# A change to a kernel

A Trainium2 kernel in raw Bass. Each change is traced through the code before it is run; then its result is given, and at the end why.

## The inputs

From the reference program:

~~~python
D_MODEL = 2048
BATCH = 1
SEQ = 1024
DEPTH = 1
DEC_BATCH = 1
DEC_SEQ = 64
PAST_LEN = 512
CHUNK = 64
HEAD_DIM = 64
N_HEADS_A = D_MODEL // (2 * HEAD_DIM)
N_KV_A = 2
G_A = N_HEADS_A // N_KV_A
WINDOW = 128
WINDOW_CHUNKS = WINDOW // CHUNK
N_HEADS_B = D_MODEL // (2 * HEAD_DIM)
N_KV_B = 2
G_B = N_HEADS_B // N_KV_B
N_IDX_HEADS = 8
IDX_DIM = 64
TOPK_MAX = 256
QUERY_BLOCK = 128
NUM_BUCKETS = 32
MAX_DISTANCE = 128
WIDTH_A = N_HEADS_A * HEAD_DIM
WIDTH_B = N_HEADS_B * HEAD_DIM
D_MIX = WIDTH_A + WIDTH_B
IN_SIZES = (WIDTH_A, N_KV_A * HEAD_DIM, N_KV_A * HEAD_DIM, WIDTH_A,
            WIDTH_B, N_KV_B * HEAD_DIM, N_KV_B * HEAD_DIM, WIDTH_B,
            N_IDX_HEADS * IDX_DIM, IDX_DIM, N_IDX_HEADS)
N_IN = sum(IN_SIZES)
ALPHA = (2.0 * DEPTH) ** 0.25
BETA = (8.0 * DEPTH) ** -0.25
LN_EPS = 1e-5
kernel_name = "hymba_swa_sink_dsa_streaming_step"
_drawn_inputs = setup_inputs
def setup_inputs(seed: int = 0) -> dict:
    key = jax.random.key(seed)
    ks = jax.random.split(key, 17)
    f32 = jnp.float32
    n = jax.random.normal
    win = min(WINDOW, PAST_LEN)
    return {
        'x_prompt': n(ks[0], (BATCH, SEQ, D_MODEL), f32),
        'x_sample': n(ks[1], (DEC_BATCH, DEC_SEQ, D_MODEL), f32),
        'cache_a_k': n(ks[2], (DEPTH, DEC_BATCH, win, N_KV_A, HEAD_DIM), f32),
        'cache_a_v': n(ks[3], (DEPTH, DEC_BATCH, win, N_KV_A, HEAD_DIM), f32),
        'cache_b_k': n(ks[4], (DEPTH, DEC_BATCH, PAST_LEN, N_KV_B, HEAD_DIM), f32),
        'cache_b_v': n(ks[5], (DEPTH, DEC_BATCH, PAST_LEN, N_KV_B, HEAD_DIM), f32),
        'cache_b_kidx': n(ks[6], (DEPTH, DEC_BATCH, PAST_LEN, IDX_DIM), f32),
        'c_prompt': n(ks[7], (BATCH, D_MODEL), f32),
        'c_sample': n(ks[8], (DEC_BATCH, D_MODEL), f32),
        'w_in': n(ks[9], (DEPTH, D_MODEL, N_IN), f32) * D_MODEL ** -0.5,
        'w_out': n(ks[10], (DEPTH, D_MIX, D_MODEL), f32) * (D_MIX ** -0.5 * BETA),
        'sink_a': 0.5 * n(ks[11], (DEPTH, N_HEADS_A), f32),
        'w_ada': n(ks[12], (DEPTH, D_MODEL, 3 * D_MODEL), f32) * (0.5 * D_MODEL ** -0.5),
        'b_ada': 0.02 * n(ks[13], (DEPTH, 3 * D_MODEL), f32),
        'ln_g': 1.0 + 0.02 * n(ks[14], (DEPTH, D_MODEL), f32),
        'ln_b': 0.02 * n(ks[15], (DEPTH, D_MODEL), f32),
        'rel_bias': 0.2 * n(ks[16], (NUM_BUCKETS, N_HEADS_A + N_HEADS_B), f32),
    }
def setup_inputs(seed=0):
    import zlib
    import numpy as np
    out = dict(_drawn_inputs(seed))
    spreads = {}
    factors = {'cache_a_k': 8.0,
     'cache_a_v': 8.0,
     'cache_b_k': 7.13,
     'cache_b_v': 5.862,
     'cache_b_kidx': 6.795,
     'sink_a': 58.73,
     'ln_g': 7.732,
     'ln_b': 7.648,
     'rel_bias': 8.0}
    for name, (base, spread) in spreads.items():
        noise = np.random.default_rng([zlib.crc32(name.encode()), seed]).standard_normal(out[name].shape)
        drawn = base * np.exp(spread * noise) if base else spread * noise
        out[name] = __import__('jax').numpy.asarray(drawn.astype(out[name].dtype))
    for name, factor in factors.items():
        out[name] = (out[name] * factor).astype(out[name].dtype)
    return out
~~~

## The kernel

This version passes the check below. Parts that the changes do not touch are left out, as marked.

~~~python
from contextlib import ExitStack
import concourse.bass as bass
from concourse import mybir
F32 = mybir.dt.float32
F32R = mybir.dt.float32r
BF16 = mybir.dt.bfloat16
ALU = mybir.AluOpType
ACT = mybir.ActivationFunctionType
AX_X = mybir.AxisListType.X
ds = bass.ds
P = 128
D = 2048
KT = D // P
PROMPT, SAMPLE = 1024, 64
TOK = PROMPT + SAMPLE
NTILE = PROMPT // P + 1
PAST = 512
WIN = 128
HD = 64
CHUNK = 64
IDX_HEADS = 8
TOPK_P, TOPK_S = 256, (PAST + SAMPLE) // 4
ALPHA = 2.0 ** 0.25
EPS = 1e-5
MASKED = -1e30
TAKEN = -3e38
QA, KA, VA, GA, QB, KB, VB, GB, QI, KI, N_IN = 0, 1024, 1152, 1280, 2304, 3328, 3456, 3584, 4608, 5120, 5192
TCH = [(0, 364), (364, 728), (728, 1088)]
WCH = 4
RAW, SPLIT = 4, 2
Y_GROUPS = [range(0, 5), range(5, NTILE)]
Y_BANKS = [[(0, 1), (2, 3), (4,)], [(5, 6), (7,), (8,)]]
YC = 256
YN = D // YC
YK = 2
YG = KT // YK
REL0, NREL = -255, 384
def tile_rows(t):
    return P if t < NTILE - 1 else SAMPLE
def idx_keys(t):
    return P * (t + 1) if t < NTILE - 1 else PAST + SAMPLE
IDX_TILES = list(range(2, NTILE))
SC_OFF, at = {}, 0
# ... lines 44 to 46 left out
SC_COLS = at
MK_OFF, at = {}, 0
# ... lines 49 to 51 left out
MK_COLS = at
IDX_PIECES = [(t, k, min(k + 512, idx_keys(t))) for t in IDX_TILES for k in range(0, idx_keys(t), 512)]
class Count:
    def __init__(self, ctx, nc, name, credit=0):
        self.sem, self.credit = ctx.enter_context(nc.semaphore(name)), credit
    def at(self, n):
        return n + self.credit
class Group:
    def __init__(self, name):
        self.a = name == "a"
        self.cache = WIN if self.a else PAST
        self.keys = PROMPT + self.cache + SAMPLE
        self.blocks = self.keys // P + 1
        self.s_slots = 3 if self.a else 2
        self.p_slots = 6 if self.a else 3
        self.t_lag, self.v_lag = (4, 5) if self.a else (3, 3)
        self.gate_lag = self.v_lag + 2 if self.a else 6
        self.pt_slots = 2
        self.units = [(pp, t, h) for pp in range(2) for t in range(NTILE) for h in range(2)]
        self.pieces = []
        for u, (_, t, _) in enumerate(self.units):
            b = self.block_list(t)
            cut = [b] if self.a else ([b[:4], b[4:]] if len(b) > 4 else [b])
            self.pieces += [(u, c) for c in cut]
    def span(self, t):
        if t == NTILE - 1:
            return PROMPT, self.keys
        return (max(0, P * (t - 1)) if self.a else 0), P * (t + 1)
    def block_list(self, t):
        lo, hi = self.span(t)
        return list(range(lo // P, (hi + P - 1) // P))
    def block_rows(self, b):
        return CHUNK if b == self.blocks - 1 else P
    def near(self, t):
        lo, hi = self.span(t)
        if t == NTILE - 1:
            return hi - lo - 192, hi - lo, 0, 192
        n = min(256, hi - lo)
        return hi - lo - n, hi - lo, 256 - n, 256
def program(nc, io, outs, upto=4):
    ctx = ExitStack()
    with ctx:
        build(nc, ctx, io, outs, upto)
def build(nc, ctx, io, outs, upto):
    def sb(name, shape, dt=F32, where=ctx):
        return where.enter_context(nc.sbuf_tensor(name, shape, dt))
    def sem(name):
        return ctx.enter_context(nc.semaphore(name))
    counts = []
    def count(name, credit=0):
        counts.append(Count(ctx, nc, name, credit))
        return counts[-1]
    lines_d = nc.dram_tensor("bias_lines", (2, 16, NREL), F32, kind="Internal").ap()
    tabs_d = nc.dram_tensor("bias_tables", (32, P, 256), F32, kind="Internal").ap()
    z_d = nc.dram_tensor("z_transposed", (4, 1024, TOK), F32, kind="Internal").ap()
    kta_d = nc.dram_tensor("keys_a_transposed", (P, PROMPT + WIN + SAMPLE), F32, kind="Internal").ap()
    ktb_d = nc.dram_tensor("keys_b_transposed", (P, PROMPT + PAST + SAMPLE), F32, kind="Internal").ap()
    va_d = nc.dram_tensor("values_a", (PROMPT, P), F32, kind="Internal").ap()
    gate_d = nc.dram_tensor("gate_rows", (2, D), F32, kind="Internal").ap()
# ... lines 111 to 141 left out
    psum = ctx.enter_context(nc.psum_tensor("psum", [P, 8, 512], F32))
# ... lines 143 to 152 left out
    def chained():
        chain[0] += 1
        return chain[0]
# ... lines 156 to 169 left out
    idx = sb("indexer", [P, 3648])
# ... lines 171 to 175 left out
    gpart = sb("gate_part", [2, 4, 256], where=s2)
# ... lines 177 to 180 left out
    masks = idx[:, 0:MK_COLS // 2].bitcast(BF16)
    cache_in = stage[:, 0:896]
    kv_out = stage[:, 896:2048].rearrange("p (t c) -> p t c", t=NTILE)
    gate_ring = [stage[:, 1024 * i:1024 * i + 1024].rearrange("p (k n) -> p k n", k=4) for i in range(2)]
    s3 = ExitStack()
    over_stage = sb("over_stage", [P, 2048], where=s3)
    gT = over_stage[:, 0:TOK]
    mix = over_stage[:, TOK:TOK + 2 * P].rearrange("p (i n) -> p i n", i=2)
    over_zev = sb("over_z_evacuated", [P, 2 * TOK], where=s3)
    kz = sb("keys_transposed", [P, 2, 1600], where=s3)
    q_early = sb("q_transposed", [P, TOK], where=s3)
    tabs_early = sb("bias_tables_sb", [P, 2, 256], where=s3)
    qT = [q_early[:, :], over_zev[:, 0:TOK]]
    tabs = [tabs_early[:, :, :], over_zev[:, TOK:TOK + 512].rearrange("p (h c) -> p h c", h=2)]
    stat = sb("softmax_stats", [P, 6, 8], where=s3)
    s3.close()
    v_sb = idx[:, 2592:2592 + 13 * HD].rearrange("p (b d) -> p b d", d=HD)
    halves = [raw[:, i, :] for i in range(4)] + [p_more[:, 512 * i:512 * i + 512] for i in range(2)]
    pslot = [halves, [raw[:, 0:2, :].rearrange("p a b -> p (a b)"), raw[:, 2:4, :].rearrange("p a b -> p (a b)"), p_more[:, :]]]
    s4 = ExitStack()
    y_first = sb("y_rows", [P, 5, D], where=s4)
    lnst = sb("ln_stats", [P, 4, 5], where=s4)
    s4.close()
    at = [0]
    def of_idx(n):
        at[0] += n
        return idx[:, at[0] - n:at[0]]
# ... lines 208 to 214 left out
    def y_rows(g, i):
        if g == 0:
            return y_first[:, i, :].rearrange("p (k n) -> p k n", n=P)
        return plain[:, 0, :, P * i:P * i + P]
# ... lines 219 to 240 left out
    kv_stored = count("kv_stored")
    gw_loaded = [count(f"gw_loaded{s}") for s in range(2)]
    gw_used = count("gw_used", 2)
    g_copied = count("g_copied", 1)
    g_sum = count("g_sum")
    g_stored = count("g_stored")
    g_free = count("g_free", 1)
# ... lines 248 to 250 left out
    HEAD = [(KI, 72)] + [(QI + P * i, P) for i in range(4)] + [(KA, P), (VA, P), (KB, P), (VB, P)]
    NH = len(HEAD)
    LOOP = [QA, GA, QB, GB]
    NM = NH + 8 * len(LOOP)
    def logit_units(pair):
        return [("logit", pair, h, t, a, b) for t, a, b in IDX_PIECES for h in range(2)]
    def token_units(m, tiles):
        return [("token", m, tiles[i:i + 4]) for i in range(0, len(tiles), 4)]
    SMALL = {0: [("cache_ki",), ("cache_bk",), ("cache_ak",)],
# ... lines 260 to 263 left out
    def small_after(m, ch):
        u = SMALL.get(m, [])
        if m == NH:
            return u
        n = (len(u) + WCH - 1) // WCH
        return u[n * ch:n * ch + n]
    def bank(i):
        return psum[:, i, :]
    def z_bank(m, c):
        return bank(3 * (m % 2) + c)
    def small_bank(n):
        return bank(6 + n % 2)
    groups = [Group("a"), Group("b")]
    S3 = []
    for g, n in zip(groups, "ab"):
        names = {}
        for k, credit in dict(kv_loaded=0, q_loaded0=0, q_loaded1=0, tab_loaded0=0, tab_loaded1=0, g_loaded=0,
                              tab_masked=0, s_ready=19, near_added=0, max_ready=19, shifted=6, exp_done=0,
                              rden_ready=0, normed=0, t_ready=6, pt_ready=2, pv_done=2,
                              gated=2, mix_lo=2).items():
            names[k] = count(f"{n}_{k}", credit)
        S3.append(names)
    y_done = count("y_done", 1)
    y_read = count("y_read", 10)
    y_added = count("y_added", 1)
    gate_loaded = count("gate_loaded")
# ... lines 290 to 294 left out
    def y_tile(g, n, i):
        return n * len(Y_GROUPS[g]) + (YN * len(Y_GROUPS[0]) * g + i + 1)
    GATE_LOADS = [16 * (g + 1 + 1 + len(tiles)) for g, tiles in enumerate(Y_GROUPS)]
    Z_STORES = 16
    KT_STORES = 6
    KV_STORES = 11
    kt_stored = count("kt_stored")
    SMALL_UNITS = sum(len(v) for v in SMALL.values())
    W2 = 3 * NM
    def pieces_before(g, u):
        if u < 0:
            return -sum(1 for v, _ in g.pieces if v >= len(g.units) + u)
        return sum(1 for v, _ in g.pieces if v < u)
    def s_psum(g, u):
        if g.a:
            return bank(u % 3)
        return psum[:, 2 * (u % 2):2 * (u % 2) + 2, :].rearrange("p b n -> p (b n)")
    def row_of(ap, offset, n):
        return bass.AP(ap.tensor, offset, [[0, P], [1, n]])
    def flat(ap):
        return ap.rearrange("p a n -> p (a n)")
    block = ctx.enter_context(nc.Block())
    @block.sync
    def _(sp):
# ... lines 319 to 328 left out
        with sp.Fori(0, 4) as j:
            for k in range(KT):
                sp.wait_ge(ada_used.sem, ada_used.at(j * KT + (k + 1 - 4)))
                sp.dma_start(ada[:, k % 4, :, :], w_ada[:, k, 0:2, ds(j * 512, 512)]).then_inc(ada_loaded[k % 4].sem, 16)
                if k == 3:
                    sp.wait_ge(xT_ready.sem, xT_ready.at(j * 4))
                    sp.dma_start(xb[:, 0:8, :], x_p[:, :, ds(j * 512, 512)]).then_inc(x_loaded.sem, 16)
                    sp.dma_start(xb[0:SAMPLE, 8, :], x_s[:, ds(j * 512, 512)]).then_inc(x_loaded.sem, 16)
        def load_w(m, ch, col, width):
            sp.wait_ge(lo_ready.sem, lo_ready.at(m * WCH + (ch + 1 - RAW)))
            sp.dma_start(raw3[ch][:, :, 0:width], w_in[:, WCH * ch:WCH * ch + WCH, ds(col, width)])\
              .then_inc(raw_loaded[ch].sem, 16)
# ... lines 341 to 344 left out
                sp.wait_ge(ada_used.sem, ada_used.at(4 * KT))
                sp.wait_ge(xT_ready.sem, xT_ready.at(16))
                sp.wait_ge(hl_ready.sem, hl_ready.at(16))
                sp.dma_start(cache_in[:, 0:256].rearrange("p (b d) -> p b d", d=HD), cache_ki.rearrange("(b p) d -> p b d", p=P)).then_inc(cache_loaded.sem, 16)
                sp.dma_start(cache_in[:, 256:768].rearrange("p (b d) -> p b d", d=P), cache_bk.rearrange("(b p) d -> p b d", p=P)).then_inc(cache_loaded.sem, 16)
                sp.dma_start(cache_in[:, 768:896], cache_ak).then_inc(cache_loaded.sem, 16)
        sp.wait_ge(kv_stored.sem, kv_stored.at(16 * KV_STORES))
        with sp.Fori(0, 8) as r:
            for b, col in enumerate(LOOP):
                for ch in range(WCH):
                    load_w(r * 4 + (NH + b), ch, r * P + col, P)
                sp.wait_ge(gw_used.sem, gw_used.at(r * 4 + (b + 1 - 2)))
                sp.dma_start(gate_ring[b % 2], w_ada[:, 4 * b:4 * b + 4, 2, ds(r * 256, 256)]).then_inc(gw_loaded[b % 2].sem, 16)
        if upto < 3:
            return
        sp.wait_ge(zs[0].sem, zs[0].at(16 * (Z_STORES - 1)))
        sp.wait_ge(kt_stored.sem, kt_stored.at(16 * KT_STORES))
        sp.wait_ge(tabs_stored.sem, tabs_stored.at(16))
        sp.wait_ge(mask_ready.sem, mask_ready.at(1))
        for gi, g in enumerate(groups):
# ... lines 365 to 369 left out
            if gi:
                sp.wait_ge(S3[0]["pv_done"].sem, S3[0]["pv_done"].at(4 * len(groups[0].pieces)))
                sp.wait_ge(S3[0]["gated"].sem, S3[0]["gated"].at(72))
            with sp.Fori(0, 2) as kv:
                sp.wait_ge(s["pv_done"].sem, s["pv_done"].at(kv * (2 * len(g.pieces))))
                for half in range(2):
                    sp.dma_start(kz[64 * half:64 * half + 64, half, 0:g.keys], kt_src[ds(kv * 64, 64), :]).then_inc(s["kv_loaded"].sem, 16)
                sp.dma_start(v_sb[:, 0:8, :], v_src.rearrange("(b p) d -> p b d", p=P)[:, :, ds(kv * 64, 64)]).then_inc(s["kv_loaded"].sem, 16)
                sp.dma_start(v_sb[:, 8:8 + nc_b, :], vc_src.rearrange("(b p) d -> p b d", p=P)[:, :, ds(kv * 64, 64)]).then_inc(s["kv_loaded"].sem, 16)
                sp.dma_start(v_sb[0:64, 8 + nc_b, :], vn_src[:, ds(kv * 64, 64)]).then_inc(s["kv_loaded"].sem, 16)
                with sp.Fori(0, 2) as jj:
                    body = kv * 2 + jj
                    for pp in range(2):
                        pair = body * 2 + pp
                        sp.wait_ge(s["s_ready"].sem, s["s_ready"].at(body * 36 + 18 * (pp - 1)))
                        sp.dma_start(qT[pp], z_d[2 * gi, ds(pair * P, P), :]).then_inc(s[f"q_loaded{pp}"].sem, 16)
                        sp.wait_ge(s["max_ready"].sem, s["max_ready"].at(body * 36 + 18 * (pp - 1)))
                        sp.dma_start(tabs[pp], tabs_d[ds(pair * 2 + 16 * gi, 2)].rearrange("h p c -> p h c")).then_inc(s[f"tab_loaded{pp}"].sem, 16)
                        sp.wait_ge(s["gated"].sem, s["gated"].at(body * 18 + 9 * pp))
                        if g.a and pp == 0:
                            sp.wait_ge(gw_used.sem, gw_used.at(32))
                            for z in zs:
                                sp.wait_ge(z.sem, z.at(16 * Z_STORES))
                        sp.dma_start(gT[:, :], z_d[2 * gi + 1, ds(pair * P, P), :]).then_inc(s["g_loaded"].sem, 16)
        if upto < 4:
            return
        sp.wait_ge(S3[1]["pv_done"].sem, S3[1]["pv_done"].at(4 * len(groups[1].pieces)))
        sp.wait_ge(S3[1]["mix_lo"].sem, S3[1]["mix_lo"].at(72))
        sp.wait_ge(g_stored.sem, g_stored.at(16 * 8))
        for g, tiles in enumerate(Y_GROUPS):
            with sp.Fori(0, YN // 2) as n2:
                for nn in range(2):
                    n = n2 * 2 + nn
                    c = n + YN * g
                    for k in range(YG):
                        sp.wait_ge(lo_ready.sem, lo_ready.at(c * YG + (k + NM * WCH + 1 - RAW)))
                        sp.dma_start(raw[:, k % RAW, :].rearrange("p (k n) -> p k n", k=YK),
                                     w_out[:, YK * k:YK * k + YK, ds(n * YC, YC)]).then_inc(raw_loaded[k % RAW].sem, 16)
                        if k == RAW:
                            sp.wait_ge(y_added.sem, y_added.at(y_tile(g, n - 1, len(tiles) - 1)))
                            for w in range(g + 1):
                                sp.dma_start(gatec[:, w, :], row_of(gate_d, n * YC + w * D, YC)).then_inc(gate_loaded.sem, 16)
                            sp.dma_start(b_gate, row_of(io["b_ada"], n * YC + 2 * D, YC)).then_inc(gate_loaded.sem, 16)
                            full = [t for t in tiles if t < NTILE - 1]
                            for i, t in enumerate(full):
                                sp.dma_start(xres[:, i, :, :], x_p[:, t, ds(n * YC, YC)].rearrange("p (k n) -> p k n", n=P)).then_inc(gate_loaded.sem, 16)
                            if g:
                                sp.dma_start(xres[0:SAMPLE, len(full), :, :], x_s[:, ds(n * YC, YC)].rearrange("p (k n) -> p k n", n=P)).then_inc(gate_loaded.sem, 16)
            if g == 0:
                sp.wait_ge(y_done.sem, y_done.at(3 * YN))
# ... lines 420 to 422 left out
    def _(act):
# ... lines 424 to 426 left out
        with act.Fori(0, 4) as j:
            act.wait_ge(mod_ready.sem, mod_ready.at(j + 1))
            for dt in range(4):
# ... lines 430 to 432 left out
                XT = psum[:, 3 * (dt % 2):3 * (dt % 2) + 3, :].rearrange("p b n -> p (b n)")
# ... lines 434 to 436 left out
                ins.then_inc(hf_ready.sem, 1)
        def hi_of(m, ch, width=P):
            act.wait_ge(raw_loaded[ch].sem, raw_loaded[ch].at(m * 16 + 16))
            if ch == 1:
                act.wait_ge(z_done.sem, z_done.at(m * 3))
            else:
                act.wait_ge(w_used.sem, w_used.at(m * 3 + (0, 0, 1, 2)[ch]))
            act.activation(whi[:, ch % SPLIT, :].rearrange("p (k n) -> p k n", k=WCH)[:, :, 0:width],
                           raw3[ch][:, :, 0:width], ACT.Copy).then_inc(hi_ready.sem, 1)
# ... lines 446 to 448 left out
        def small_unit(u):
            n = ln[0]
            ln[0] += 1
            B = small_bank(n)
# ... lines 453 to 488 left out
            elif u[0] == "token":
# ... lines 490 to 500 left out
                if ts[-1] == 8:
# ... lines 502 to 507 left out
                    if po is not None:
                        act.dma_start(po.rearrange("(t p) d -> p t d", p=P), kv_out[:, 0:8, :]).then_inc(kv_stored.sem, 16)
                    act.dma_start(so, kv_out[0:64, 8, :]).then_inc(kv_stored.sem, 16)
        def z_chunks(m, parity, dst, scale=1.0, func=ACT.Copy):
            for c, (a, b) in enumerate(TCH):
                act.wait_ge(z_done.sem, z_done.at(m * 3 + (c + 1)))
                ins = act.activation(dst[:, a:b], bank(3 * parity + c)[:, 0:b - a], func, scale=scale)
            ins.then_inc(z_read.sem, 1)
        hi_of(0, 0, 72)
        for m, (col, width) in enumerate(HEAD):
# ... lines 518 to 526 left out
            if m == 0:
                for c, (a, b) in enumerate(TCH):
                    act.wait_ge(z_done.sem, z_done.at(c + 1))
                    Z = bank(c)
# ... lines 531 to 537 left out
            else:
                if m == 1:
                    act.wait_ge(kt_stored.sem, kt_stored.at(32))
                if m in (3, 4):
                    act.wait_ge(l_done.sem, l_done.at(6 + 24 * (m - 2)))
# ... lines 543 to 546 left out
                if m == 7:
                    act.wait_ge(l_done.sem, l_done.at(6 + 24 * 4 + 1))
                    act.wait_ge(kt_stored.sem, kt_stored.at(32 + 32))
                if m == 8:
                    act.wait_ge(l_done.sem, l_done.at(6 + 24 * 4 + 1 + 3))
                z_chunks(m, parity, zev[:, parity, :])
                if m in (5, 7):
                    act.wait_ge(z_read.sem, z_read.at(m + 1))
                    dst = kta_d if m == 5 else ktb_d
                    act.dma_start(dst[:, 0:PROMPT], zev[:, parity, 0:PROMPT]).then_inc(kt_stored.sem, 16)
                    act.dma_start(dst[:, dst.shape[1] - SAMPLE:dst.shape[1]], zev[:, parity, PROMPT:TOK]).then_inc(kt_stored.sem, 16)
        for u in small_after(NH, 0):
            small_unit(u)
        act.wait_ge(kt_stored.sem, kt_stored.at(16 * KT_STORES))
        def main_tiles(r, last=False):
            for b, col in enumerate(LOOP):
                m = r * 4 + (NH + b)
                parity = (NH + b) % 2
                for ch in range(1, WCH):
                    hi_of(m, ch)
                if b < 3 or not last:
                    hi_of(m + 1, 0)
                if b == 3:
                    act.wait_ge(gw_used.sem, gw_used.at(r * 4 + 4))
                    act.wait_ge(g_free.sem, g_free.at(r))
                    for i in range(4):
                        ins = act.activation(gpart[:, i, :], bank(6)[32 * i:32 * i + 2, 0:256], ACT.Copy)
                    ins.then_inc(g_copied.sem, 1)
                act.wait_ge(zs[parity].sem, zs[parity].at((r * 2 + b // 2) * 16))
                is_q = col in (QA, QB)
                z_chunks(m, parity, zev[:, parity, :], HD ** -0.5 if is_q else 1.0, ACT.Copy if is_q else ACT.Silu)
                act.wait_ge(z_read.sem, z_read.at(m + 1))
                act.dma_start(z_d[b, ds(r * P, P), :], zev[:, parity, :]).then_inc(zs[parity].sem, 16)
        hi_of(NH, 0)
        with act.Fori(0, 7) as r:
            main_tiles(r)
        main_tiles(7, last=True)
        if upto < 3:
            act.wait_ge(kv_stored.sem, kv_stored.at(16 * KV_STORES))
            return
        for gi, g in enumerate(groups):
            s = S3[gi]
            NP = len(g.pieces)
            if gi:
                act.wait_ge(S3[0]["pv_done"].sem, S3[0]["pv_done"].at(4 * len(groups[0].pieces)))
            with act.Fori(0, 4) as body:
                def exp(u):
                    pp, t, h = g.units[u]
                    r, n = tile_rows(t), g.span(t)[1] - g.span(t)[0] + g.a
                    st = stat[0:r, u % 6, :]
                    act.wait_ge(s["shifted"].sem, s["shifted"].at(body * 36 + (u + 1)))
                    pa = pslot[gi][u % g.p_slots][0:r, 0:n]
                    act.activation(pa, pa, ACT.Exp, bias=st[:, 1:2], accum_out=st[:, 2:3]).then_inc(s["exp_done"].sem, 1)
                def copy_T(k):
# ... lines 601 to 605 left out
                    T = bank(4 + k % 2)
# ... lines 607 to 621 left out
        def hi_out(g, n, k):
            c = n + YN * g
            act.wait_ge(raw_loaded[k % RAW].sem, raw_loaded[k % RAW].at(c * (16 * YG // RAW) + (16 * (k // RAW + 1) + 16 * NM)))
            if k == 1:
                act.wait_ge(y_done.sem, y_done.at(c * 3))
            else:
                act.wait_ge(w_used.sem, w_used.at(c * (YG - 1) + (W2 + max(k - 1, 0))))
            act.activation(whi[:, k % SPLIT, :], raw[:, k % RAW, :], ACT.Copy).then_inc(hi_ready.sem, 1)
        def std(g):
            act.wait_ge(ln_var.sem, ln_var.at(g + 1))
            act.activation(lnst[:, 2, :], lnst[:, 1, :], ACT.Sqrt).then_inc(ln_std.sem, 1)
        def store_y(g):
            for i, t in enumerate(Y_GROUPS[g]):
                r = tile_rows(t)
                act.wait_ge(ln_done.sem, ln_done.at(t + 1))
                act.dma_start((y_p[P * t:P * t + P, :] if t < 8 else y_s).rearrange("p (k n) -> p k n", n=P), y_rows(g, i)[0:r])\
                   .then_inc(y_stored.sem, 16)
# ... lines 639 to 651 left out
        store_y(1)
        act.wait_ge(y_stored.sem, y_stored.at(16 * NTILE))
        act.wait_ge(kv_stored.sem, kv_stored.at(16 * KV_STORES))
    @block.gpsimd
    def _(pool):
        pool.wait_ge(lines_ready.sem, lines_ready.at(1))
        pool.dma_start(lines_d.rearrange("g h n -> h g n"), line[:, :, :]).then_inc(lines_stored.sem, 16)
        pool.wait_ge(lines_stored.sem, lines_stored.at(16))
        pool.dma_start(tabs_d, bass.AP(lines_d.tensor, 127, [[NREL, 32], [-1, P], [1, 256]])).then_inc(tabs_stored.sem, 16)
        with pool.Fori(0, 4) as j:
            for dt in range(4):
                n = j * 4 + dt
                pool.wait_ge(hh_ready.sem, hh_ready.at(n + 1))
                k = j * 4 + dt
                pool.tensor_tensor(hl[:, ds(k, 1), :].rearrange("p a n -> p (a n)"), hf[:, dt % 2, :],
                                   hh[:, ds(k, 1), :].rearrange("p a n -> p (a n)").bitcast(F32), ALU.subtract).then_inc(hl_ready.sem, 1)
        def lo_of(m, ch, width=P):
            pool.wait_ge(hi_ready.sem, hi_ready.at(m * WCH + (ch + 1)))
            v = lambda w: w[:, ch % SPLIT, :].rearrange("p (k n) -> p k n", k=WCH)[:, :, 0:width]
            pool.tensor_tensor(v(wlo), raw3[ch][:, :, 0:width], v(whi).bitcast(F32), ALU.subtract).then_inc(lo_ready.sem, 1)
        for m, (col, width) in enumerate(HEAD):
            for ch in range(WCH):
                lo_of(m, ch, width)
        with pool.Fori(0, 8) as r:
            for b in range(4):
                for ch in range(WCH):
                    lo_of(r * 4 + (NH + b), ch)
            pool.wait_ge(g_copied.sem, g_copied.at(r + 1))
            for i in range(3):
                pool.tensor_tensor(gpart[:, 0, :], gpart[:, 0, :], gpart[:, i + 1, :], ALU.add).then_inc(g_sum.sem, 1)
                pool.wait_ge(g_sum.sem, g_sum.at(r * 3 + (i + 1)))
            pool.dma_start(gate_d[:, ds(r * 256, 256)], gpart[:, 0, :]).then_inc(g_stored.sem, 16)
            pool.wait_ge(g_stored.sem, g_stored.at(r * 16 + 16))
            pool.sem_inc(g_free.sem, 1)
        if upto < 3:
            return
        for gi, g in enumerate(groups):
            s = S3[gi]
            with pool.Fori(0, 4) as body:
                def norm(u):
                    pp, t, h = g.units[u]
                    r, n = tile_rows(t), g.span(t)[1] - g.span(t)[0]
                    pool.wait_ge(s["rden_ready"].sem, s["rden_ready"].at(body * 36 + (u + 1)))
                    pool.sem_inc(waits_apart.sem, 1)
                    pa = pslot[gi][u % g.p_slots][0:r, 0:n]
                    pool.tensor_scalar(pa, pa, stat[0:r, u % 6, 5:6], 1.0, ALU.mult, ALU.mult).then_inc(s["normed"].sem, 1)
                def mix_lo(i):
                    pp, t = i // NTILE, i % NTILE
                    r = tile_rows(t)
                    pool.wait_ge(s["gated"].sem, s["gated"].at(body * 18 + (i + 1)))
                    kt_ = body * 2 + (pp + 8 * gi)
                    sl = lambda w: w[:, ds(kt_, 1), P * t:P * t + r].rearrange("p a n -> p (a n)")
                    pool.tensor_tensor(sl(hl), mix[:, i % 2, 0:r], sl(hh).bitcast(F32), ALU.subtract).then_inc(s["mix_lo"].sem, 1)
                for step in range(36 + g.gate_lag):
                    if step < 36:
# ... lines 707 to 712 left out
        with pool.Fori(0, YN * len(Y_GROUPS)) as c:
            for k in range(YG):
                pool.wait_ge(hi_ready.sem, hi_ready.at(c * YG + (k + NM * WCH + 1)))
                pool.tensor_tensor(wlo[:, k % SPLIT, :], raw[:, k % RAW, :], whi[:, k % SPLIT, :].bitcast(F32), ALU.subtract).then_inc(lo_ready.sem, 1)
    @block.vector
    def _(dve):
        dve.wait_ge(small_T.sem, small_T.at(1))
        dve.tensor_copy(cT[:, :], bank(0)[:, 0:32]).then_inc(small_c.sem, 1)
        dve.wait_ge(small_T.sem, small_T.at(2))
        dve.tensor_copy(b_col[:, :], bank(1)[:, 0:48]).then_inc(small_c.sem, 1)
        dve.wait_ge(small_T.sem, small_T.at(3))
        dve.tensor_copy(line[:, 0, :], bank(2)[0:16, 0:NREL])
        dve.tensor_copy(line[:, 1, 0:1], bank(3)[0:16, 0:1]).then_inc(dve_chain.sem, 1)
        dve.wait_ge(dve_chain.sem, chained())
        dve.tensor_scalar(line[:, 1, 1:NREL], bank(3)[0:16, 1:NREL], line[:, 1, 0:1], None, ALU.subtract)
# ... lines 728 to 733 left out
        with dve.Fori(0, 4) as j:
# ... lines 735 to 741 left out
            MT = bank(7)[:, 0:16].rearrange("p (e w) -> p e w", w=2)
# ... lines 743 to 756 left out
        for pair in range(4):
# ... lines 758 to 802 left out
        dve.memset(kz[0:64, 1, :], 0.0).then_inc(k_zeroed.sem, 1)
        dve.wait_ge(lo_ready.sem, lo_ready.at(NM * WCH))
        dve.wait_ge(mask_ready.sem, mask_ready.at(1))
        for gi, g in enumerate(groups):
            s = S3[gi]
            NP = len(g.pieces)
            if gi:
                dve.wait_ge(S3[0]["t_ready"].sem, S3[0]["t_ready"].at(4 * len(groups[0].pieces)))
                dve.wait_ge(S3[0]["mix_lo"].sem, S3[0]["mix_lo"].at(72))
            with dve.Fori(0, 4) as body:
                def shift(u):
                    pp, t, h = g.units[u]
                    r = tile_rows(t)
                    lo, hi = g.span(t)
                    nlo, nhi, tlo, thi = g.near(t)
                    n = hi - lo
                    st = stat[0:r, u % 6, :]
                    if t == 0 and h == 0:
                        dve.wait_ge(s[f"tab_loaded{pp}"].sem, s[f"tab_loaded{pp}"].at(body * 16 + 16))
                        if g.a:
                            dve.memset(tabs[pp][0:64, :, 192:256], MASKED)
                            dve.memset(tabs[pp][64:128, :, 0:64], MASKED).then_inc(s["tab_masked"].sem, 1)
                            dve.wait_ge(s["tab_masked"].sem, s["tab_masked"].at(body * 2 + (pp + 1)))
                    dve.wait_ge(s["s_ready"].sem, s["s_ready"].at(body * 36 + (u + 1)))
                    S = s_psum(g, u)[0:r, 0:n]
# ... lines 828 to 833 left out
                    if g.a:
                        dve.tensor_tensor_reduce(pa, S, tab, 1.0, -3e38, ALU.add, ALU.max, st[:, 0:1]).then_inc(s["max_ready"].sem, 1)
                        head = body * 4 + (2 * pp + h)
                        dve.tensor_copy(pslot[gi][u % g.p_slots][0:r, n:n + 1], sinkb[0:r, ds(head, 1)])
# ... lines 838 to 840 left out
                    else:
                        dve.tensor_tensor(S[:, nlo:nhi], S[:, nlo:nhi], tab, ALU.add).then_inc(s["near_added"].sem, 1)
                        dve.wait_ge(s["near_added"].sem, s["near_added"].at(body * 36 + (u + 1)))
                        dve.sem_inc(waits_apart.sem, 1)
                        mk = masks[0:r, MK_OFF[t]:MK_OFF[t] + n]
                        dve.tensor_tensor_reduce(pa, S, mk, 1.0, -3e38, ALU.add, ALU.max, st[:, 0:1]).then_inc(s["max_ready"].sem, 1)
                        dve.wait_ge(s["max_ready"].sem, s["max_ready"].at(body * 36 + (u + 1)))
                        dve.tensor_scalar(st[:, 1:2], st[:, 0:1], -1.0, None, ALU.mult).then_inc(s["shifted"].sem, 1)
                def denominator(u):
                    _, t, _ = g.units[u]
                    r = tile_rows(t)
                    st = stat[0:r, u % 6, :]
                    dve.wait_ge(s["exp_done"].sem, s["exp_done"].at(body * 36 + (u + 1)))
                    dve.reciprocal(st[:, 5:6], st[:, 2:3]).then_inc(s["rden_ready"].sem, 1)
                def gate(i):
                    pp, t = i // NTILE, i % NTILE
                    r = tile_rows(t)
                    if t == 0:
                        dve.wait_ge(s["g_loaded"].sem, s["g_loaded"].at(body * 32 + 16 * (pp + 1)))
                    dve.wait_ge(s["pv_done"].sem, s["pv_done"].at(body * NP + pieces_before(g, 2 * i + 2)))
                    dve.wait_ge(s["mix_lo"].sem, s["mix_lo"].at(body * 18 + (i + 1 - 2)))
                    kt_ = body * 2 + (pp + 8 * gi)
                    O, G = bank(6 + i % 2)[:, 0:r], gT[:, P * t:P * t + r]
                    dve.tensor_tensor(mix[:, i % 2, 0:r], O, G, ALU.mult)
                    dve.tensor_tensor(hh[:, ds(kt_, 1), P * t:P * t + r].rearrange("p a n -> p (a n)"), O, G, ALU.mult).then_inc(s["gated"].sem, 1)
                for step in range(36 + g.gate_lag):
                    if step < 36:
                        shift(step)
                    if 1 <= step <= 36:
# ... lines 870 to 873 left out
        if upto < 4:
            return
        dve.wait_ge(S3[1]["mix_lo"].sem, S3[1]["mix_lo"].at(72))
        dve.wait_ge(S3[1]["t_ready"].sem, S3[1]["t_ready"].at(4 * len(groups[1].pieces)))
        dve.memset(lnst[:, 1, :], 1.0).then_inc(dve_chain.sem, 1)
        dve.wait_ge(dve_chain.sem, chained())
        for g, tiles in enumerate(Y_GROUPS):
            base4 = chain[0]
            with dve.Fori(0, YN // 2) as n2:
                for nn in range(2):
# ... lines 884 to 889 left out
                    for i, t in enumerate(tiles):
# ... lines 891 to 893 left out
                        Y = bank(3 * nn + b)[0:r, YC * e:YC * e + YC].rearrange("p (k n) -> p k n", n=P)
# ... lines 895 to 927 left out
    def _(pe):
# ... lines 929 to 932 left out
        for gi in range(2):
# ... lines 934 to 964 left out
        def products(m, parity, ch, width=P):
# ... lines 966 to 968 left out
            for k in range(WCH):
                kt_ = WCH * ch + k
                w = lambda x: x[:, ch % SPLIT, P * k:P * k + width]
                for c, (a, b) in enumerate(TCH):
                    Z = bank(3 * parity + c)[0:width, 0:b - a]
# ... lines 974 to 981 left out
        def small_unit(u):
            n = ln[0]
            ln[0] += 1
            B = small_bank(n)
            pe.wait_ge(l_read.sem, l_read.at(n + 1 - 2))
            if u[0] == "cache_ki":
                pe.wait_ge(cache_loaded.sem, cache_loaded.at(48))
                for b in range(4):
                    ins = pe.transpose(B[0:64, P * b:P * b + P], cache_in[:, HD * b:HD * b + HD], ident[:, :])
            elif u[0] == "cache_bk":
                for b in range(4):
                    ins = pe.transpose(B[:, P * b:P * b + P], cache_in[:, 256 + P * b:384 + P * b], ident[:, :])
            elif u[0] == "cache_ak":
                ins = pe.transpose(B[:, 0:P], cache_in[:, 768:896], ident[:, :])
            elif u[0] == "wi":
                pe.wait_ge(z_read.sem, z_read.at(1))
                for t in range(NTILE):
                    r = tile_rows(t)
                    ins = pe.matmul(B[0:r, 8 * t:8 * t + 8], wi_rows[64:72, P * t:P * t + r], ident[64:72, 64:72], start=True, stop=True)
            elif u[0] == "ki":
                for i, t in enumerate(u[1]):
                    r = tile_rows(t)
                    src = kidup[0:64, P * t:P * t + r] if t < 8 else kidup[0:64, 1536:1600]
                    ins = pe.transpose(B[0:r, 64 * i:64 * i + 64], src, ident[0:64, 0:64])
            elif u[0] == "logit":
                _, pair, h, t, a, b = u
                pe.wait_ge(z_read.sem, z_read.at(pair + 2))
                r = tile_rows(t)
                ko = 0 if t < NTILE - 1 else PROMPT
                q = zev[64 * h:64 * h + 64, (pair + 1) % 2, P * t:P * t + r]
                ins = pe.matmul(B[0:r, 0:b - a], q, kidup[64 * h:64 * h + 64, ko + a:ko + b], start=True, stop=True)
            elif u[0] == "token":
                _, m, ts = u
                pe.wait_ge(z_read.sem, z_read.at(m + 1))
                for i, t in enumerate(ts):
                    r = tile_rows(t)
                    ins = pe.transpose(B[0:r, P * i:P * i + P], zev[:, m % 2, P * t:P * t + r], ident[:, :])
            ins.then_inc(l_done.sem, 1)
# ... lines 1020 to 1026 left out
        pe.wait_ge(l_read.sem, l_read.at(sum(len(v) for v in SMALL.values())))
        with pe.Fori(0, 8) as r:
            for b in range(4):
                m = r * 4 + (NH + b)
                for ch in range(WCH):
                    products(m, (NH + b) % 2, ch)
                    if ch == 1:
                        pe.wait_ge(gw_loaded[b % 2].sem, gw_loaded[b % 2].at(r * 32 + 16 * (b // 2 + 1)))
                        if b == 0:
                            pe.wait_ge(g_copied.sem, g_copied.at(r))
                        for i in range(4):
                            ins = pe.matmul(bank(6)[32 * i:32 * i + 2, 0:256], cTv[:, 4 * b + i, :], gate_ring[b % 2][:, i, :],
# ... lines 1039 to 1042 left out
        for gi, g in enumerate(groups):
            s = S3[gi]
            NP = len(g.pieces)
            if gi:
                pe.wait_ge(S3[0]["max_ready"].sem, S3[0]["max_ready"].at(4 * 36))
                pe.wait_ge(S3[0]["gated"].sem, S3[0]["gated"].at(4 * 18))
            else:
                pe.wait_ge(z_read.sem, z_read.at(NM))
                pe.wait_ge(g_copied.sem, g_copied.at(8))
                pe.wait_ge(k_zeroed.sem, k_zeroed.at(1))
            with pe.Fori(0, 4) as body:
                def q_k(u):
                    pp, t, h = g.units[u]
                    r = tile_rows(t)
                    lo, hi = g.span(t)
                    if t == 0 and h == 0:
                        pe.wait_ge(s[f"q_loaded{pp}"].sem, s[f"q_loaded{pp}"].at(body * 16 + 16))
                        if pp == 0:
                            pe.wait_ge(s["kv_loaded"].sem, s["kv_loaded"].at((body // 2) * 80 + 80))
                    pe.wait_ge(s["max_ready"].sem, s["max_ready"].at(body * 36 + (u + 1 - g.s_slots)))
                    if r < P:
                        pe.sem_inc(waits_apart.sem, 1)
                    S = s_psum(g, u)
# ... lines 1066 to 1069 left out
                def transposes(k):
# ... lines 1071 to 1077 left out
                    T = bank(4 + k % 2)
# ... lines 1079 to 1082 left out
                        ins = pe.transpose(T[0:n, r * i:r * i + r], pslot[gi][u % g.p_slots][0:r, a:a + n], ident[0:r, 0:r])
                    ins.then_inc(s["t_ready"].sem, 1)
                def p_v(k):
                    u, blocks = g.pieces[k]
                    pp, t, h = g.units[u]
                    r = tile_rows(t)
                    i_t = NTILE * pp + t
                    bl = g.block_list(t)
                    if h == 0 and blocks[0] == bl[0]:
                        pe.wait_ge(s["gated"].sem, s["gated"].at(body * 18 + (i_t + 1 - 2)))
                    pe.wait_ge(s["pt_ready"].sem, s["pt_ready"].at(body * NP + (k + 1)))
                    if r < P:
                        pe.sem_inc(waits_apart.sem, 1)
                    O = bank(6 + i_t % 2)[64 * h:64 * h + 64, 0:r]
# ... lines 1097 to 1110 left out
        if upto < 4:
            return
        pe.wait_ge(S3[1]["mix_lo"].sem, S3[1]["mix_lo"].at(72))
        pe.wait_ge(S3[1]["max_ready"].sem, S3[1]["max_ready"].at(4 * 36))
        for g, tiles in enumerate(Y_GROUPS):
            with pe.Fori(0, YN // 2) as n2:
                for nn in range(2):
                    n = n2 * 2 + nn
                    for k in range(KT):
                        q, part = k // YK, YC * (k % YK)
                        if k % YK == 0:
                            pe.wait_ge(lo_ready.sem, lo_ready.at((n + YN * g) * YG + (q + NM * WCH + 1)))
                        w_hi, w_lo = (w[:, q % SPLIT, part:part + YC] for w in (whi, wlo))
                        for b, pair in enumerate(Y_BANKS[g]):
                            if k == 0:
                                pe.wait_ge(y_read.sem, y_read.at(y_tile(g, n - 2, pair[-1] - tiles[0])))
                            Yb = bank(3 * nn + b)
                            for e, t in enumerate(pair):
                                r = tile_rows(t)
                                tok = slice(P * t, P * t + r)
                                Y = Yb[0:r, YC * e:YC * e + YC]
# ... lines 1132 to 1140 left out
_INS = ["x_prompt", "x_sample", "cache_a_k", "cache_a_v", "cache_b_k", "cache_b_v", "cache_b_kidx", "c_prompt",
        "c_sample", "w_in", "w_out", "sink_a", "w_ada", "b_ada", "ln_g", "ln_b", "rel_bias"]
_OUTS = [(1, 1024, 2048), (1, 64, 2048),
         (1, 1, 128, 2, 64), (1, 1, 128, 2, 64), (1, 1, 1024, 2, 64), (1, 1, 1024, 2, 64), (1, 1, 1024, 64),
         (1, 1, 64, 2, 64), (1, 1, 64, 2, 64), (1, 1, 64, 2, 64), (1, 1, 64, 2, 64), (1, 1, 64, 64)]
def _bucket(rel):
    n = abs(rel)
    b = n if n < 8 else min(8 + max(k for k in range(16) if n * n >= 64 * 2 ** k), 15)
    return b + (16 if rel > 0 else 0)
def kernel(**inputs):
# ... lines 1151 to 1156 left out
    def give(name, a):
        arrays[f"in_{name}_dram"] = a
        args[name] = nc.dram_tensor(f"in_{name}_dram", a.shape, _mybir.dt.from_np(a.dtype), kind="ExternalInput").ap()
# ... lines 1160 to 1166 left out
    outs = [nc.dram_tensor(f"out_{i}_dram", s, F32, kind="ExternalOutput").ap() for i, s in enumerate(_OUTS)]
# ... lines 1168 to 1171 left out
~~~

## The check

Each version is built for the chip and then run in the instruction-level simulator with its race detector on. The run must end, and the outputs must be finite and agree with the reference within bounds. A version can fail by a data race, a semaphore race, a deadlock, NaN or inf, wrong values, a read of memory that it has not written, or a refusal by the build. The simulator fills memory that was never written with NaN and refuses most reads of bytes that still belong to an earlier tile.

## Change 1, to the kernel above

~~~diff
--- before.py
+++ after.py
@@ -63,11 +63,12 @@
         self.keys = PROMPT + self.cache + SAMPLE
         self.blocks = self.keys // P + 1
         self.s_slots = 3 if self.a else 2
+        self.order = list(range(NTILE)) if self.a else [7, 0, 6, 1, 5, 2, 4, 3, 8]
         self.p_slots = 6 if self.a else 3
         self.t_lag, self.v_lag = (4, 5) if self.a else (3, 3)
         self.gate_lag = self.v_lag + 2 if self.a else 6
         self.pt_slots = 2
-        self.units = [(pp, t, h) for pp in range(2) for t in range(NTILE) for h in range(2)]
+        self.units = [(pp, t, h) for pp in range(2) for t in self.order for h in range(2)]
         self.pieces = []
         for u, (_, t, _) in enumerate(self.units):
             b = self.block_list(t)
@@ -184,7 +185,7 @@
     gate_ring = [stage[:, 1024 * i:1024 * i + 1024].rearrange("p (k n) -> p k n", k=4) for i in range(2)]
     s3 = ExitStack()
     over_stage = sb("over_stage", [P, 2048], where=s3)
-    gT = over_stage[:, 0:TOK]
+    g_first = over_stage[:, 0:TOK]
     mix = over_stage[:, TOK:TOK + 2 * P].rearrange("p (i n) -> p i n", i=2)
     over_zev = sb("over_z_evacuated", [P, 2 * TOK], where=s3)
     kz = sb("keys_transposed", [P, 2, 1600], where=s3)
@@ -192,8 +193,10 @@
     tabs_early = sb("bias_tables_sb", [P, 2, 256], where=s3)
     qT = [q_early[:, :], over_zev[:, 0:TOK]]
     tabs = [tabs_early[:, :, :], over_zev[:, TOK:TOK + 512].rearrange("p (h c) -> p h c", h=2)]
-    stat = sb("softmax_stats", [P, 6, 8], where=s3)
+    g_last = sb("g_transposed", [P, TOK], where=s3)
+    gT = [g_first, g_last[:, :]]
     s3.close()
+    stat = idx[:, 3424:3472].rearrange("p (s c) -> p s c", s=6)
     v_sb = idx[:, 2592:2592 + 13 * HD].rearrange("p (b d) -> p b d", d=HD)
     halves = [raw[:, i, :] for i in range(4)] + [p_more[:, 512 * i:512 * i + 512] for i in range(2)]
     pslot = [halves, [raw[:, 0:2, :].rearrange("p a b -> p (a b)"), raw[:, 2:4, :].rearrange("p a b -> p (a b)"), p_more[:, :]]]
@@ -277,10 +280,10 @@
     S3 = []
     for g, n in zip(groups, "ab"):
         names = {}
-        for k, credit in dict(kv_loaded=0, q_loaded0=0, q_loaded1=0, tab_loaded0=0, tab_loaded1=0, g_loaded=0,
+        for k, credit in dict(kv_loaded=0, q_loaded0=0, q_loaded1=0, tab_loaded0=0, tab_loaded1=0, g_loaded0=0, g_loaded1=0,
                               tab_masked=0, s_ready=19, near_added=0, max_ready=19, shifted=6, exp_done=0,
                               rden_ready=0, normed=0, t_ready=6, pt_ready=2, pv_done=2,
-                              gated=2, mix_lo=2).items():
+                              gated=11, mix_lo=2).items():
             names[k] = count(f"{n}_{k}", credit)
         S3.append(names)
     y_done = count("y_done", 1)
@@ -348,11 +351,12 @@
                 sp.dma_start(cache_in[:, 0:256].rearrange("p (b d) -> p b d", d=HD), cache_ki.rearrange("(b p) d -> p b d", p=P)).then_inc(cache_loaded.sem, 16)
                 sp.dma_start(cache_in[:, 256:768].rearrange("p (b d) -> p b d", d=P), cache_bk.rearrange("(b p) d -> p b d", p=P)).then_inc(cache_loaded.sem, 16)
                 sp.dma_start(cache_in[:, 768:896], cache_ak).then_inc(cache_loaded.sem, 16)
-        sp.wait_ge(kv_stored.sem, kv_stored.at(16 * KV_STORES))
         with sp.Fori(0, 8) as r:
             for b, col in enumerate(LOOP):
                 for ch in range(WCH):
                     load_w(r * 4 + (NH + b), ch, r * P + col, P)
+                if b == 0:
+                    sp.wait_ge(kv_stored.sem, kv_stored.at(16 * KV_STORES))
                 sp.wait_ge(gw_used.sem, gw_used.at(r * 4 + (b + 1 - 2)))
                 sp.dma_start(gate_ring[b % 2], w_ada[:, 4 * b:4 * b + 4, 2, ds(r * 256, 256)]).then_inc(gw_loaded[b % 2].sem, 16)
         if upto < 3:
@@ -385,12 +389,13 @@
                         sp.dma_start(qT[pp], z_d[2 * gi, ds(pair * P, P), :]).then_inc(s[f"q_loaded{pp}"].sem, 16)
                         sp.wait_ge(s["max_ready"].sem, s["max_ready"].at(body * 36 + 18 * (pp - 1)))
                         sp.dma_start(tabs[pp], tabs_d[ds(pair * 2 + 16 * gi, 2)].rearrange("h p c -> p h c")).then_inc(s[f"tab_loaded{pp}"].sem, 16)
-                        sp.wait_ge(s["gated"].sem, s["gated"].at(body * 18 + 9 * pp))
+                        sp.wait_ge(s["gated"].sem, s["gated"].at(body * 18 + 9 * (pp - 1)))
                         if g.a and pp == 0:
                             sp.wait_ge(gw_used.sem, gw_used.at(32))
+                            sp.wait_ge(g_free.sem, g_free.at(8))
                             for z in zs:
                                 sp.wait_ge(z.sem, z.at(16 * Z_STORES))
-                        sp.dma_start(gT[:, :], z_d[2 * gi + 1, ds(pair * P, P), :]).then_inc(s["g_loaded"].sem, 16)
+                        sp.dma_start(gT[pp], z_d[2 * gi + 1, ds(pair * P, P), :]).then_inc(s[f"g_loaded{pp}"].sem, 16)
         if upto < 4:
             return
         sp.wait_ge(S3[1]["pv_done"].sem, S3[1]["pv_done"].at(4 * len(groups[1].pieces)))
@@ -557,21 +562,23 @@
                     act.dma_start(dst[:, dst.shape[1] - SAMPLE:dst.shape[1]], zev[:, parity, PROMPT:TOK]).then_inc(kt_stored.sem, 16)
         for u in small_after(NH, 0):
             small_unit(u)
-        act.wait_ge(kt_stored.sem, kt_stored.at(16 * KT_STORES))
         def main_tiles(r, last=False):
             for b, col in enumerate(LOOP):
                 m = r * 4 + (NH + b)
                 parity = (NH + b) % 2
-                for ch in range(1, WCH):
-                    hi_of(m, ch)
-                if b < 3 or not last:
-                    hi_of(m + 1, 0)
+                hi_of(m, 1)
+                hi_of(m, 2)
                 if b == 3:
                     act.wait_ge(gw_used.sem, gw_used.at(r * 4 + 4))
                     act.wait_ge(g_free.sem, g_free.at(r))
                     for i in range(4):
                         ins = act.activation(gpart[:, i, :], bank(6)[32 * i:32 * i + 2, 0:256], ACT.Copy)
                     ins.then_inc(g_copied.sem, 1)
+                hi_of(m, 3)
+                if b < 3 or not last:
+                    hi_of(m + 1, 0)
+                if b == 0:
+                    act.wait_ge(kt_stored.sem, kt_stored.at(16 * KT_STORES))
                 act.wait_ge(zs[parity].sem, zs[parity].at((r * 2 + b // 2) * 16))
                 is_q = col in (QA, QB)
                 z_chunks(m, parity, zev[:, parity, :], HD ** -0.5 if is_q else 1.0, ACT.Copy if is_q else ACT.Silu)
@@ -675,12 +682,13 @@
         with pool.Fori(0, 8) as r:
             for b in range(4):
                 for ch in range(WCH):
+                    if (b, ch) == (3, 3):
+                        pool.wait_ge(g_copied.sem, g_copied.at(r + 1))
+                        for i in range(3):
+                            pool.tensor_tensor(gpart[:, 0, :], gpart[:, 0, :], gpart[:, i + 1, :], ALU.add).then_inc(g_sum.sem, 1)
+                            pool.wait_ge(g_sum.sem, g_sum.at(r * 3 + (i + 1)))
+                        pool.dma_start(gate_d[:, ds(r * 256, 256)], gpart[:, 0, :]).then_inc(g_stored.sem, 16)
                     lo_of(r * 4 + (NH + b), ch)
-            pool.wait_ge(g_copied.sem, g_copied.at(r + 1))
-            for i in range(3):
-                pool.tensor_tensor(gpart[:, 0, :], gpart[:, 0, :], gpart[:, i + 1, :], ALU.add).then_inc(g_sum.sem, 1)
-                pool.wait_ge(g_sum.sem, g_sum.at(r * 3 + (i + 1)))
-            pool.dma_start(gate_d[:, ds(r * 256, 256)], gpart[:, 0, :]).then_inc(g_stored.sem, 16)
             pool.wait_ge(g_stored.sem, g_stored.at(r * 16 + 16))
             pool.sem_inc(g_free.sem, 1)
         if upto < 3:
@@ -696,7 +704,7 @@
                     pa = pslot[gi][u % g.p_slots][0:r, 0:n]
                     pool.tensor_scalar(pa, pa, stat[0:r, u % 6, 5:6], 1.0, ALU.mult, ALU.mult).then_inc(s["normed"].sem, 1)
                 def mix_lo(i):
-                    pp, t = i // NTILE, i % NTILE
+                    pp, t = i // NTILE, g.order[i % NTILE]
                     r = tile_rows(t)
                     pool.wait_ge(s["gated"].sem, s["gated"].at(body * 18 + (i + 1)))
                     kt_ = body * 2 + (pp + 8 * gi)
@@ -817,7 +825,7 @@
                     nlo, nhi, tlo, thi = g.near(t)
                     n = hi - lo
                     st = stat[0:r, u % 6, :]
-                    if t == 0 and h == 0:
+                    if (t, h) == (g.order[0], 0):
                         dve.wait_ge(s[f"tab_loaded{pp}"].sem, s[f"tab_loaded{pp}"].at(body * 16 + 16))
                         if g.a:
                             dve.memset(tabs[pp][0:64, :, 192:256], MASKED)
@@ -853,14 +861,14 @@
                     dve.wait_ge(s["exp_done"].sem, s["exp_done"].at(body * 36 + (u + 1)))
                     dve.reciprocal(st[:, 5:6], st[:, 2:3]).then_inc(s["rden_ready"].sem, 1)
                 def gate(i):
-                    pp, t = i // NTILE, i % NTILE
+                    pp, t = i // NTILE, g.order[i % NTILE]
                     r = tile_rows(t)
-                    if t == 0:
-                        dve.wait_ge(s["g_loaded"].sem, s["g_loaded"].at(body * 32 + 16 * (pp + 1)))
+                    if t == g.order[0]:
+                        dve.wait_ge(s[f"g_loaded{pp}"].sem, s[f"g_loaded{pp}"].at(body * 16 + 16))
                     dve.wait_ge(s["pv_done"].sem, s["pv_done"].at(body * NP + pieces_before(g, 2 * i + 2)))
                     dve.wait_ge(s["mix_lo"].sem, s["mix_lo"].at(body * 18 + (i + 1 - 2)))
                     kt_ = body * 2 + (pp + 8 * gi)
-                    O, G = bank(6 + i % 2)[:, 0:r], gT[:, P * t:P * t + r]
+                    O, G = bank(6 + i % 2)[:, 0:r], gT[pp][:, P * t:P * t + r]
                     dve.tensor_tensor(mix[:, i % 2, 0:r], O, G, ALU.mult)
                     dve.tensor_tensor(hh[:, ds(kt_, 1), P * t:P * t + r].rearrange("p a n -> p (a n)"), O, G, ALU.mult).then_inc(s["gated"].sem, 1)
                 for step in range(36 + g.gate_lag):
@@ -1055,7 +1063,7 @@
                     pp, t, h = g.units[u]
                     r = tile_rows(t)
                     lo, hi = g.span(t)
-                    if t == 0 and h == 0:
+                    if (t, h) == (g.order[0], 0):
                         pe.wait_ge(s[f"q_loaded{pp}"].sem, s[f"q_loaded{pp}"].at(body * 16 + 16))
                         if pp == 0:
                             pe.wait_ge(s["kv_loaded"].sem, s["kv_loaded"].at((body // 2) * 80 + 80))
@@ -1086,7 +1094,7 @@
                     u, blocks = g.pieces[k]
                     pp, t, h = g.units[u]
                     r = tile_rows(t)
-                    i_t = NTILE * pp + t
+                    i_t = u // 2
                     bl = g.block_list(t)
                     if h == 0 and blocks[0] == bl[0]:
                         pe.wait_ge(s["gated"].sem, s["gated"].at(body * 18 + (i_t + 1 - 2)))
~~~

### Trace

**Step 1. The diff in order.**
- `Group.order`: identity for a, `[7,0,6,1,5,2,4,3,8]` for b; `units` and `pieces` follow it.
- `gT` becomes `[g_first, g_last]`; `g_last` is a new `[P,1088]` in `s3`. `stat` moves to `idx[:, 3424:3472]`.
- `g_loaded` splits into `g_loaded0/1`; `gated` credit goes 2 to 11.
- SP: the `kv_stored` wait moves inside the weight loop; the gate load waits one pair later and adds `g_free.at(8)`.
- ACT: the `gpart` copy comes before `hi_of(m,3)`; `kt_stored` is waited at b == 0.
- Pool: the gate sum moves ahead of `lo_of` (3,3).
- `mix_lo`, `shift`, `gate`, `q_k`, `p_v` take positions and tiles from the order.

**Step 2. Does `stat` in `idx` overlap live data?** `v_sb` starts at 2592 and takes 13*64 = 832 columns, ending at 3424. `stat` takes 6*8 = 48, ending at 3472, below 3648. `masks` starts at column 0; `MK_COLS` is left out, but one column per key per tile gives 128+256+...+1024+576 = 5184 bf16, or 2592 words, just where `v_sb` begins. Earlier indexer occupants are partly unseen. DVE passes `dve.wait_ge(mask_ready.sem, mask_ready.at(1))` and then `s_ready` for each unit before writing `st`. `s_ready` comes from PE after every indexer matmul and `ki` transpose, and the Trainium skill's TensorE page says matmuls complete in program order. Later, `of_idx` tiles reuse `idx`: SP and DVE wait `mix_lo` 72 of group b, and the last `mix_lo` follows the last `norm`, through `gated`, `pv_done` and the normalised P. Old readers are out by then.

**Step 3. Does the new `s3` fit, and what lies under `g_last`?** Words: 2048 + 2176 + 3200 + 1088 + 512 + 1088 = 10112, or 40448 bytes. `s4` is 5*2048 + 20 = 10260 words, or 41040 bytes. If both stacks open at one base, as the closings suggest, the peak does not rise. `g_last` is words 9024 to 10112, where `s2` tensors such as `gpart` may lie. Its first writer is SP at pp = 1 of body 0. By then SP has passed `gw_used.at(32)`, `g_free.at(8)`, both `zs` and `mask_ready`. `g_free` starts at 1 and Pool adds 1 after each `g_stored` wait, 8 in all, so the required 9 arrives only after the last `gpart` DMA. `cTv` reads, if there, end with `gw_used` 32. In the y phase `y_first` row 4 covers these bytes; DVE, whose gates read them, first waits `mix_lo` 72, which includes every gate. The operand is ordinary SBUF.

**Step 4. Are the two gate buffers protected?** SP waits `gated.at(body*18 + 9*(pp-1))`. Body 0: pp 0 needs -9+11 = 2, pp 1 needs 11, both met by the initial credit 11. Body 1: pp 0 needs 9 real gates, exactly the body 0 pp 0 gates that read `gT[0]`; pp 1 needs 18. Body 3: 45 and 54, again the preceding users. DVE waits `g_loaded{pp}.at(body*16+16)`: 16, 32, 48, 64. Each next DMA on that semaphore follows the gates that followed the wait, so two never overlap on it. Group b's loads follow `S3[0]["gated"].at(72)`. The `at()` helper carries the new credit to every printed user; the seeding is left out but takes `credit` from `Count`.

Could SP block? At pp = 1 it wants only the previous body's gates; at the next pp = 0 only this body's first nine, whose Q and gate data are already issued. That is looser than before, so no cycle appears.

**Step 5. Is the b order consistent?** Unit u = 18*pp + 2*position + h, so `i_t = u // 2` is 9*pp + position. First trip: u 0,1 is t 7, i 0, bank 6; u 2,3 is t 0, bank 7. Position 4 gives u 8,9, t 5, bank 6. Last: u 34,35, t 8, i 17, bank 7. `gate(i)` uses `bank(6 + i % 2)` and waits `pieces_before(g, 2*i+2)`, both by position, while `gT[pp]`, `hh`, `hl` are sliced by `P*t` with `t = g.order[i % NTILE]`. `mix` ring and waits stay on i.

The loads of Q, tables and gates must be awaited at the first unit: all three conditions now test `g.order[0]`, which is 7 for b. Had `t == 0` stayed, unit 0 would run unguarded; it did not.

Is a wrap credit exceeded? In b, t 7 to 4 and t 8 have two pieces, t 0 to 3 one. The last three units are now (3,h1), (8,h0), (8,h1): 1+2+2 = 5 pieces, against the former 6; `t_ready` credit 6 covers a three-slot lookback. `pieces_before` counts actual pieces. P slots (u%3) and score slots (u%2) also wrap evenly over 36. Lines of `copy_T`, `transposes`, `p_v` and the step schedules are left out; printed lags are in units.

**Step 6. Does moving `kv_stored` expose `stage`?** For r 0, b 0 SP issues four `load_w` into `raw3`, then waits 176, then writes `gate_ring[0]` over `stage`. Ring 1 is later in SP order. The stores are issued by ACT in the small units before its main loop, so they do not depend on SP's later work.

**Step 7. Does `kt_stored` still guard `zev`?** Stores at m 5 and 7 read parity 1. The first new writer is m = 9, parity 1, after `kt_stored.at(96)` at b == 0. The earlier `hi_of` calls touch only `whi`. Covered.

**Step 8. Can the gate reordering cycle?** At b = 3 ACT performs `hi_of` 1 and 2, then waits `gw_used` r*4+4. PE raises it after ch 1 and its gate matmuls, needing `lo_ready` of ch 1 (Pool is free there) and the gate load, which waits `gw_used` r*4+2 from b = 1. `hi_of(m,2)` needs ch 0 used only. ACT then copies; Pool at (3,3) waits `g_copied` r+1, sums, and runs `lo_of` 3 after ACT's `hi_of` 3. SP's next load of chunk 3 waits that `lo`, with the b = 3 gate load already issued. r 0: `g_free.at(0)` is 1, met by credit. r 7: needs 8, after seven real increments; the eighth follows `g_stored` 128.

Each sum waits on `g_sum` before the next and before the DMA. PE's next write of bank 6 waits `g_copied.at(r)` at b = 0, so the bank read is ordered too.

**Step 9. Weighing.** No failing access is found. The riskiest new access is the first `g_last` load, over possible `gpart` bytes, closed by `sp.wait_ge(g_free.sem, g_free.at(8))`; next is `stat` in `idx`, closed by `mask_ready`, `s_ready` and `mix_lo` 72. What remains is unseen lines that might assume tile order or hold another `idx` occupant. The forecast is a pass.

Verdict before the run: it passes the check (chance of passing: 85 in 100).

### Result

The version passed the check.

## Why change 1 passed

A near version deadlocked:

~~~text
DeadlockException: Deadlock detected!
simulate(): machine quiescent with 5 timeline(s) still parked — deadlock:
  Core 0: PE waits for DVE, DVE waits for PE.
  The program has branches, so an instruction said to be still to come may never run.
  Core 0: PE is stuck at I-10057 (RegisterAlu, just before kernel.py:1107): b_gated (Sem187) is 11 and must be >= 17. DVE I-5385 (TensorTensor, kernel.py:873) would add 1, but comes 30 instructions after I-5333, where DVE is stuck; 17 more instructions would add to it.
[cut]
~~~

From that version to this one:

~~~diff
--- before.py
+++ after.py
@@ -1095,5 +1095,5 @@
                     pp, t, h = g.units[u]
                     r = tile_rows(t)
-                    i_t = NTILE * pp + t
+                    i_t = u // 2
                     bl = g.block_list(t)
                     if h == 0 and blocks[0] == bl[0]:
~~~

The change most easily breaks where group b's new `order` meets code that still counts by tile. `p_v` waits on `gated` for position `i_t` and picks `bank(6 + i_t % 2)`; DVE's `gate(i)` counts by position and reads `bank(6 + i % 2)`. `i_t = u // 2` keeps both on one numbering.

The near version kept `i_t = NTILE * pp + t`. Group b's unit 0 has t = 7, so with `gated=11` PE waits for 7 + 1 - 2 + 11 = 17 while the semaphore holds its credit of 11: the message's "is 11 and must be >= 17". The six missing increments come from `gate`, and the first `gate` waits for `pv_done` of the two t = 7 units, four pieces that PE has not begun. The part on DVE's own wait is cut. After its `pv_done` wait, `gate` prints only the `mix_lo` wait and two multiplies, while the message puts the increment 30 instructions after DVE's stop, so DVE is probably held before that wait, perhaps at the `s_ready` of a later unit. That increment too would have to come from the stalled PE, which agrees with "PE waits for DVE, DVE waits for PE".

With `u // 2` unit 0 waits for 10, which the credit covers, and position j waits for j - 1 gates, the two-bank lag. The old formula would also have put unit 0 in bank 7 while `gate(0)` reads bank 6 (not run). In the kernel before the change, `units` ran in tile order, so both formulas agreed. The deciding rule comes from the code: an increment must not depend on the wait that it satisfies.

On a chip. No chip run of this version is shown, and a pass in the simulator leaves that open.

The trace in hindsight. The forecast was right. Step 5 decided it: it recounts `i_t = u // 2` as position and matches `gate`'s bank and `pieces_before` to it, the very line whose absence hangs the near version. It did not work out the wait of 17 that tile numbering would give, and step 9 ranked the `g_last` load as riskier.

Step 1 is false in "the gate load waits one pair later": `9 * pp` became `9 * (pp - 1)`, so it waits for nine gates fewer, the pair before; step 4 has this right ("looser than before").

The recounted sums 10112, 10260, 5184 and 5 against 6 pieces hold. Steps 2, 3 and 5 leaned on left-out lines (idx occupants, the stack base, step schedules); the pass settles those doubts for the simulator only.

To carry over. When a change reorders a loop's units, check that each ring slot, bank and semaphore count on both engines follows the position in the new order while data slices follow the tile. Compute the first unit's wait against the initial credit.
